# A change to a kernel

A Trainium2 kernel in Tile. Each change is traced through the code before it is run; then its result is given, and at the end why.

## The inputs

From the reference program:

~~~python
D_MODEL = 1024
BATCH = 1
SEQ = 2048
DEPTH = 1
PLE_DIM = 256
D_MIX = D_MODEL
W_GRP = D_MIX // 4
N_HEADS_GRP = 4
HEAD_DIM = W_GRP // N_HEADS_GRP
GMLP_CHUNK = 128
RGLRU_CONV = 4
RGLRU_C = 8.0
HGRN_CHUNK = 64
POOL_WINDOWS = (2, 4, 8, 16)
D_FF = 2816
FFN_CONV = 3
EPS = 1e-6
COLS_A = 2 * W_GRP
COLS_B = 2 * W_GRP
COLS_C = 4 * W_GRP
COLS_D = W_GRP
OFF_B = COLS_A
OFF_C = OFF_B + COLS_B
OFF_D = OFF_C + COLS_C
D_PROJ = OFF_D + COLS_D
kernel_name = "hymba_style_gmlp_rglru_hgrn2_pool_hybrid"
~~~

The reference program's inputs, by name, type and shape:

~~~text
x: float32 [1, 2048, 1024]
p: float32 [1, 1, 2048, 256]
norm1_g: float32 [1, 1024]
w_in: float32 [1, 1024, 2304]
a_ln_g: float32 [1, 256]
a_ln_b: float32 [1, 256]
a_ws: float32 [1, 4, 128, 128]
a_bs: float32 [1, 4, 128]
b_conv_w: float32 [1, 4, 256]
b_conv_b: float32 [1, 256]
b_wa: float32 [1, 4, 64, 64]
b_ba: float32 [1, 256]
b_wx: float32 [1, 4, 64, 64]
b_bx: float32 [1, 256]
b_lam: float32 [1, 256]
c_lb: float32 [1, 256]
c_norm_g: float32 [1, 64]
d_w: float32 [1, 4, 64, 64]
d_scale: float32 [1, 256]
w_out: float32 [1, 1024, 1024]
norm2_g: float32 [1, 1024]
w_up: float32 [1, 1024, 5632]
ffn_conv_w: float32 [1, 3, 5632]
ffn_conv_b: float32 [1, 5632]
w_down: float32 [1, 2816, 1024]
norm3_g: float32 [1, 1024]
w_pe: float32 [1, 256, 1024]
w_pg: float32 [1, 1024, 1024]
final_g: float32 [1024]
~~~

## The kernel

This version passes the check below. Parts that the changes do not touch are left out, as marked.

~~~python
import itertools
from contextlib import ExitStack
from types import SimpleNamespace
import numpy as np
import concourse.bass as bass
import concourse.tile as tile
from concourse import mybir
from concourse.masks import make_identity
from concourse._compat import with_exitstack
F32 = mybir.dt.float32
F32R = mybir.dt.float32r
BF16 = mybir.dt.bfloat16
# ... lines 13 to 16 left out
P = 128
D = 1024
KD = 8
C = 512
NT = 4
FF = 2816
NJ = FF // P
EPS = 1e-6
ZCOL = dict(f0=1280, f1=1408, q0=1024, q1=1152, xb0=512, xb1=640, d0=2048, d1=2176,
            gb0=768, gb1=896, g0=1792, g1=1920, u0=0, u1=128)
ZB = list(ZCOL)
W_Z = {n: i for i, n in enumerate(ZB)}
W_IV = 14
W_OUT = W_IV + 4
W_UP = W_OUT + 8
W_DN = W_UP + 2 * NJ
W_PG = W_DN + NJ
W_PE = W_PG + 8
W_ALL = W_PE + 2
CN = {}
_n = 0
for _name, _w in (("g1", 8), ("g2", 8), ("g3", 8), ("cw", 8), ("cb", 2), ("ba", 2), ("bx", 2), ("lam", 2),
                  ("clb", 2), ("cng", 1), ("ds", 2), ("lg", 2), ("lb", 2), ("fg", 8), ("fw", 132), ("fb", 44)):
# ... lines 40 to 45 stand in the diff
    V, S, G, T = nc.vector, nc.scalar, nc.gpsimd, nc.tensor
    NCH = x.shape[0]
    cst = ctx.enter_context(tc.tile_pool(name="cst", bufs=1))
    wp = ctx.enter_context(tc.tile_pool(name="wp", bufs=2))
    sm = ctx.enter_context(tc.tile_pool(name="sm", bufs=2))
    pm = ctx.enter_context(tc.tile_pool(name="pm", bufs=2, space=PSUM))
# ... lines 52 to 58 stand in the diff
    make_identity(nc, ident)
    mhalf = cst.tile([P, 16], F32, tag="mhalf", name="mhalf")
    G.memset(mhalf, -0.5)
    ones = cst.tile([P, P], F32, tag="ones", name="ones")
    V.memset(ones, 1.0)
    onesr = cst.tile([P, P], F32R, tag="onesr", name="onesr")
    V.tensor_copy(onesr, ones)
    def cc(name, i=0, n=1):
        return col[:, CN[name] + i:CN[name] + i + n]
    ctx.enter_context(tc.manual_schedule(engines={nc.tensor.engine}))
    order = []
    for c in range(NCH):
        order += [W_Z[n] for n in ("f0", "f1", "q0", "q1")] + [W_IV + i for i in range(4)]
        order += [W_Z[n] for n in ("xb0", "xb1", "d0")]
        order += [W_Z[n] for n in (("d1", "gb0") if c else ("gb0", "d1"))]
# ... lines 74 to 97 stand in the diff
    def w_tile(dt=F32R, name="wh"):
        return wp.tile([P, D], dt, tag=name, name=name, bufs=4)
    def w_hl(raw, parts=1, eng=None):
        hi, lo = w_tile(name="wh"), w_tile(name="wl")
        w = D // parts
        for i in range(parts):
            S.activation(hi[:, i * w:(i + 1) * w], raw[:, i * w:(i + 1) * w], AF.Copy)
        for i in range(parts):
            sl = slice(i * w, (i + 1) * w)
            (eng or V).tensor_tensor(lo[:, sl], raw[:, sl], hi[:, sl].bitcast(F32), op=ALU.subtract)
        return hi, lo
    def w_up(g, v):
        H = D // 2
        a11, a12, a21, a22 = g[:, :H], g[:, H:], v[:, :H], v[:, H:]
        x1 = w_hl(g)
        sa = hks[1].tile([P, D], F32, tag="sw", name="sa", bufs=1)
        s2, s1 = sa[:, :H], sa[:, H:]
        V.tensor_tensor(s1, a21, a22, op=ALU.add)
        V.tensor_tensor(s2, s1, a11, op=ALU.subtract)
        x2 = w_hl(sa)
        V.tensor_tensor(s2, a12, s2, op=ALU.subtract)
        V.tensor_tensor(s1, a11, a21, op=ALU.subtract)
        hl = [hks[1].tile([P, H], F32R, tag=t, name=t, bufs=1) for t in ("w5h", "w5l")]
        S.activation(hl[0], a22, AF.Copy)
        V.tensor_tensor(hl[1], a22, hl[0].bitcast(F32), op=ALU.subtract)
        x3 = w_hl(sa)
        def part(x, i):
# ... lines 125 to 135 stand in the diff
        wpos[1] += 1
    def w_load_to(n):
        while wpos[0] < len(order) and wpos[0] < n:
            w_load()
    def w_ahead(eng=None):
        def ready():
# ... lines 142 to 154 stand in the diff
    def w_take(expect):
        wpos[2] += 1
        i, hi, lo = wq.pop(0)
        assert i == expect, (i, expect)
        return hi, lo
    def hkt(name):
        return hks[0].tile([P, C], F32R, tag="hk", name=name)
    def split(src, name, eng=None, mk=None):
        mk = mk or hkt
        hi = mk(name + "h")
        S.activation(hi, src, AF.Copy)
        lo = mk(name + "l")
        (eng or G).tensor_tensor(lo, src, hi.bitcast(F32), op=ALU.subtract)
        return hi, lo
    def block_k(ps, w, hT, k, terms=((1, 0), (0, 1), (0, 0))):
        ks = slice(k * P, (k + 1) * P)
        for i, (a, b) in enumerate(terms):
            T.matmul(ps, w[a][:, ks], hT[k][b], start=(k == 0 and i == 0), stop=(k == KD - 1 and i == 2))
    def block(wi, hT):
        wh, wl = w_next(wi)
        ps = pm.tile([P, C], F32, tag="mm", name="mm")
        for k in range(KD):
# ... lines 177 to 183 stand in the diff
                f, l = first and k == 0, last and k == 1
                sl = slice(i * P, (i + 1) * P)
                if tokens:
                    wsl = slice(k * C, (k + 1) * C)
                    T.matmul(acc[i], al[:, sl], wh[:, wsl], start=f, stop=False)
                    T.matmul(acc[i], ah[:, sl], wl[:, wsl], start=False, stop=False)
                    T.matmul(acc[i], ah[:, sl], wh[:, wsl], start=False, stop=l)
                else:
                    wsl = slice(k * C + i * P, k * C + (i + 1) * P)
                    T.matmul(acc[i][:, ts], wl[:, wsl], ah, start=f, stop=False)
                    T.matmul(acc[i][:, ts], wh[:, wsl], al, start=False, stop=False)
                    T.matmul(acc[i][:, ts], wh[:, wsl], ah, start=False, stop=l)
    def acc4(n=NT):
        return [pa.tile([P, C], F32, tag="acc", name="acc") for _ in range(n)]
    def acc2():
        return [pm.tile([P, C], F32, tag="mm", name="mm") for _ in range(2)]
    banks = itertools.cycle((0, 0, 0, 0, 1, 1, 0, 0, 0, 0, 1, 1))
# ... lines 201 to 206 stand in the diff
    def n_sq(N, xb, pool=False):
        sq = N.tmp() if N.n else N.sum
        if pool:
            G.tensor_tensor(sq, xb, xb, op=ALU.mult)
        else:
            S.activation(sq, xb, AF.Square)
        if N.n:
            V.tensor_tensor(N.sum, N.sum, sq, op=ALU.add)
        N.n += 1
    def n_split(N, eng=None):
        N.hls = split(N.sum, "ns", eng, N.hl)
    def n_ss(N, whole=False, eng=None):
        nt = N.sums[0].shape[1] // P
        ps = px.tile([P, C], F32, tag="mx", name="mx")
        ms = sm.tile([P, nt], F32, tag="ms", name="ms")
        if N.hls:
            for i, t in enumerate(N.hls):
                T.matmul(ps, onesr, t, start=(i == 0), stop=(i == 1))
            dg = N.tmp().rearrange("p (a b) -> p a b", a=nt)
            V.tensor_tensor(dg, ps.rearrange("p (a b) -> p a b", a=nt),
                            ident.unsqueeze(1).broadcast_to([P, nt, P]), op=ALU.mult)
            V.tensor_reduce(ms, dg, axis=mybir.AxisListType.X, op=ALU.add)
            V.tensor_scalar(ms, ms, 1.0 / D, EPS, op0=ALU.mult, op1=ALU.add)
        else:
            for i in range(nt):
                for t in N.sums:
                    T.matmul(ps[:, i:i + 1], t[:, i * P:(i + 1) * P], ones[:, 0:1], start=(t is N.sums[0]),
                             stop=(t is N.sums[-1]))
            V.tensor_scalar(ms, ps[:, :nt], 1.0 / D, EPS, op0=ALU.mult, op1=ALU.add)
        N.r = sm.tile([P, nt], F32, tag=N.rtag, name="rs", bufs=NCH if N.rtag == "rx" else 2)
        G.tensor_tensor(N.r, ms, mhalf[:, :nt], op=ALU.pow)
        if not N.late:
            n_diag(N, whole, eng)
    def n_diag(N, whole=False, eng=None, tag="r"):
        r = N.r
        nt = r.shape[1]
        sh = [P, nt, P]
        def diag(t, e, dt):
            d = N.diag(dt)[:, :nt * P].rearrange("p (a b) -> p a b", a=nt)
            e.tensor_tensor(d, ident.unsqueeze(1).broadcast_to(sh), t.unsqueeze(2).broadcast_to(sh), op=ALU.mult)
            return d.rearrange("p a b -> p (a b)")
        if whole:
            N.d = [(ones, diag(r, V, F32))]
            return
        rh = sm.tile([P, nt], F32R, tag=tag + "h", name="rh")
        V.tensor_copy(rh, r)
        rl = sm.tile([P, nt], F32, tag=tag + "l", name="rl")
        V.tensor_tensor(rl, r, rh.bitcast(F32), op=ALU.subtract)
        N.d = [(onesr, diag(rh.bitcast(F32), V, F32R)), (onesr, diag(rl, eng or G, F32R))]
    def n_rb(N, psum=False):
        n = N.d[0][1].shape[1]
        ps = px.tile([P, C], F32, tag="mx", name="mx")[:, :n]
        for i, (o, d) in enumerate(N.d):
            T.matmul(ps, o, d, start=(i == 0), stop=(i == len(N.d) - 1))
        N.rb = ps
# ... lines 262 to 267 stand in the diff
        return a
    def n_out(N, xb, gname, k, hkt=None, eng=None):
        return split(n_gain(N, xb, gname, k), "hT", eng, hkt)
    def gained(ps, g, name):
        hi = hkt(name + "h")
        S.activation(hi, ps, AF.Identity, scale=g)
        lo = hkt(name + "l")
# ... lines 275 to 284 stand in the diff
            for i in range(4):
                t = xp.tile([P, 2, C], F32, tag="x", name="x")
                nc.sync.dma_start(t, src[c, :, 2 * i:2 * i + 2])
                xs += [t[:, 0], t[:, 1]]
            return xs
        xs0 = []
        for k in range(KD):
            if k % 2 == 0:
                t = xp.tile([P, 2, C], F32, tag="x", name="x")
            xs0.append(t[:, k % 2])
# ... lines 295 to 323 left out
        def mt(tag, name=None, shape=None, bufs=1, dt=F32):
            return m1.tile(shape or [P, 2, C], dt, tag=tag, name=name or tag, bufs=bufs)
        def half(name, shape=None, dt=F32):
            return m1.tile(shape or [P, C], dt, tag="half", name=name, bufs=3)
        def hs(h):
            return slice(h * 64, (h + 1) * 64)
        def n_new1(tag="qk"):
            sr = mt("s4", "nl", [P, 2, 16 + C])
            ta = mt("s2", "na", [P, 2, 16 + C])
            tb = mt(tag, "nb")
# ... lines 334 to 341 left out
        def c_f(st, fb, ps=None):
# ... lines 343 to 351 left out
        def c_q(st, fb, ps=None):
# ... lines 353 to 384 left out
                ps = px.tile([P, 8, 64], F32, tag="mx", name="mx")
# ... lines 386 to 419 left out
            ps = px.tile([P, C], F32, tag="mx", name="mx")
# ... lines 421 to 428 left out
                ps = pa.tile([P, 2, 2, P], F32, tag="acc", name="acc")
# ... lines 430 to 433 left out
        def c_kv(st):
            st.s = []
            for i in range(2):
                pkv = pa.tile([P, 2, 2, P], F32, tag="acc", name="acc")
# ... lines 438 to 441 left out
                for n in range(2):
                    cur = sidx[0]
# ... lines 444 to 450 left out
        def c_o(st):
# ... lines 452 to 454 left out
                pso = pa.tile([P, 2, 2, P], F32, tag="acc", name="acc")
# ... lines 456 to 466 left out
            for i in range(2):
# ... lines 468 to 479 left out
                V.tensor_reduce(ssq[:, i * 8:(i + 1) * 8], osq.rearrange("p n (h v) -> p (n h) v", v=64),
                                axis=mybir.AxisListType.X, op=ALU.add)
# ... lines 482 to 498 left out
                pst = px.tile([P, C], F32, tag="mx", name="mx")
# ... lines 500 to 518 left out
                ps = px.tile([P, 2, P], F32, tag="mx", name="mx")
# ... lines 520 to 526 left out
            ps = px.tile([P, NT, P], F32, tag="mx", name="mx")
# ... lines 528 to 569 left out
        def xor(name):
            return xp.tile([P, C], F32R, tag="xo", name=name, bufs=4)
# ... lines 572 to 600 left out
                ps = px.tile([P, C], F32, tag="mx", name="mx")
# ... lines 602 to 604 left out
                ps = pa.tile([P, C], F32, tag="acc", name="acc")
# ... lines 606 to 635 left out
        def d_in(st, fb):
# ... lines 637 to 650 left out
            lo, up = hs(0), hs(1)
# ... lines 652 to 655 left out
            first = half("first", [P, 2, 16]) if st.c == 0 else None
# ... lines 657 to 668 left out
                ps = pa.tile([P, C], F32, tag="acc", name="acc")
                bdmm(ps, 4 + fb, st.ps[fb])
                st.mix[6 + fb] = gained(ps, cc("ds", fb), "mx")
        with tc.manual_schedule(engines={nc.vector.engine, nc.scalar.engine}):
# ... lines 673 to 686 left out
            psf = [pa.tile([P, C], F32, tag="acc", name="acc") for _ in range(2)]
# ... lines 688 to 696 left out
            def kk(i):
# ... lines 698 to 710 left out
            psq = [pm.tile([P, C], F32, tag="mm", name="mm")]
# ... lines 712 to 724 left out
            psq.append(block(W_Z["q1"], u1))
            st = SimpleNamespace(c=0, h1=h1, mix=[None] * 8, gg=[])
# ... lines 727 to 733 left out
            c_q(st, 1, zs[3])
            V.tensor_copy(msk, mf)
            for h in range(4):
                G.affine_select(out=ws[:, h, :], in_=ws[:, h, :], pattern=[[1, P]], compare_op=ALU.is_ge, fill=0.0,
                                base=0, channel_multiplier=-1)
        bds = [c1.tile([P, 6 * P], F32R, tag=t, name=t) for t in ("bdh", "bdl")]
        S.activation(bds[0], bdr, AF.Copy)
# ... lines 741 to 747 stand in the diff
                for fb in range(2):
                    c_f(st, fb)
                n_ss(NX[c - 1])
                for fb in range(2):
                    c_q(st, fb)
            rest = iter([lambda i=i: c_level(st, i) for i in range(7)])
            blocks = [lambda kp=kp: iv(st, kp) for kp in range(4)]
            blocks += [lambda: b_conv(st, 0), lambda: b_conv(st, 1), lambda: d_in(st, 0)]
            for i, blk in enumerate(blocks):
                blk()
                if c or i > 1:
                    next(rest)()
# ... lines 760 to 785 left out
            more = c + 1 < NCH
            if more:
                xs = load1(x, c + 1)
# ... lines 789 to 801 left out
            NX.append(n_new(lambda: sm.tile([P, C], F32, tag="xsum", name="xsum", bufs=1), None, lambda: half("xsq"), None))
            NX[c].rtag, NX[c].late = "rx", True
            for hf in range(2):
                acc = acc4() if hf == 0 else acc2() + acc4(2)
                for i, kp in enumerate((3, 1, 2, 0)):
                    moving(acc, W_OUT + hf * 4 + kp, st.mix[2 * kp:2 * kp + 2], kp == 3, kp == 0)
                    if steps:
                        steps.pop(0)()
                for i in range(4):
                    k = hf * 4 + i
                    xo = xp.tile([P, C], F32, tag="xo", name="xo", bufs=4)
                    nc.sync.dma_start(xo, x[c, :, k])
                    V.tensor_tensor(xo, xo, acc[i], op=ALU.add)
                    nc.sync.dma_start(x1d[c, :, k], xo)
                    n_sq(NX[c], xo)
    with ExitStack() as st:
        c2 = st.enter_context(tc.tile_pool(name="c2", bufs=1, reuse_waits="tile"))
        hks.append(c2)
        st.enter_context(tc.manual_schedule(engines={nc.sync.engine}))
        NP = NCH // 2
# ... lines 822 to 837 stand in the diff
            lo = mk(name + "l", dt=F32R)
            (eng or V).tensor_tensor(lo, src, hi.bitcast(F32), op=ALU.subtract)
            return hi, lo
# ... lines 841 to 891 stand in the diff
        def prod(ps, w, h, first, last):
            for kb in range(4):
                ks = slice(kb * P, (kb + 1) * P)
                for n, (a, b) in enumerate(((1, 0), (0, 1), (0, 0))):
                    T.matmul(ps, w[a][:, ks], h[kb][b], start=(first and kb == 0 and n == 0),
# ... lines 897 to 902 stand in the diff
            for e in range(2):
                rows.append(At("cr", (P, 2 + 2 * C)))
            cg, cv = rows
            lt, rt = slice(2, 2 + C), slice(2 + C, 2 + 2 * C)
            def halo(r, e, after):
                with tc.issue_after(after.ins):
                    S.activation(r[:, :2], hal[:, 2 * j + e], AF.Copy)
            a = pm.tile([P, C], F32, tag="mm", name="mm")
            prod(a, w["A11"], ops["B11"], True, False)
            halo(cg, 0, S.activation(cg[:, lt], a, AF.Copy))
            if pend:
                pend()
            b = acc1()
            prod(b, w["A12"], ops["B21"], True, True)
            V.tensor_tensor(cg[:, lt], cg[:, lt], b, op=ALU.add)
            prod(a, w["S2"], ops["T2"], False, False)
            S.activation(cg[:, rt], a, AF.Copy)
            e = acc1()
            prod(e, w["S1"], ops["T1"], True, False)
            prod(a, w["S3"], ops["T3"], False, True)
            halo(cv, 1, S.activation(cv[:, lt], a, AF.Copy))
            V.tensor_tensor(cv[:, rt], cv[:, lt], e, op=ALU.add)
            c = acc1()
            prod(c, w["A22"], ops["T4"], True, True)
            V.tensor_tensor(cv[:, lt], cv[:, lt], c, op=ALU.add)
            def conv(r, e):
                ch = j + e * NJ
                w0, w1, w2 = (cc("fw", t * 44 + ch) for t in range(3))
                if pr + 1 < NP:
                    G.tensor_copy(hal[:, 2 * j + e], r[:, 2 * C:])
                y = At("y", (P, 2 * C))
                S.activation(y, r[:, 2:], AF.Identity, bias=cc("fb", ch), scale=w2)
                V.scalar_tensor_tensor(y, r[:, 1:1 + 2 * C], w1, y, op0=ALU.mult, op1=ALU.add)
                V.scalar_tensor_tensor(y, r[:, 0:2 * C], w0, y, op0=ALU.mult, op1=ALU.add)
                return y
            yv = conv(cv, 1)
            def finish():
                prod(e, w["S4"], ops["B22"], False, True)
                V.tensor_tensor(cg[:, rt], cg[:, rt], e, op=ALU.add)
# ... lines 942 to 980 stand in the diff
                V.scalar_tensor_tensor(a[:, e], X.xs[2 * kp + e], cc("g3", 2 * kp + e), X.N.rb, op0=ALU.mult, op1=ALU.mult)
            return halves(hl2(a, mk, name="h3"))
        def gate(xv, t, pe, sq):
            V.scalar_tensor_tensor(t, t, 1.0, pe, op0=ALU.add, op1=ALU.mult)
# ... lines 985 to 1079 stand in the diff
            ts = slice(ti * 256, ti * 256 + 256)
            sums = [NF.sum[:, ts]]
            NT_ = SimpleNamespace(sums=sums, hls=None, rbt=NF.rbt, diag=NF.diag, rtag="rs", late=False)
            def sq(xv):
                t = NF.tmp()[:, ts]
                S.activation(t, xv, AF.Square)
                if ti and i == 3:
                    sums.append(t)
                else:
                    V.tensor_tensor(sums[0], sums[0], t, op=ALU.add)
            for i in range(4):
                for k in range(KD):
                    sl = slice(i * P, (i + 1) * P)
                    for j, (a, b) in enumerate(((1, 0), (0, 1), (0, 0))):
                        T.matmul(acc[i][:, ts], wt[k][a][:, sl], h3[k][b][:, ts], start=(k == 0 and j == 0),
                                 stop=(k == KD - 1 and j == 2))
                t = tt("tg")[:, ts]
                S.activation(t, acc[i][:, ts], AF.Tanh, scale=0.5)
                gate(X.xs[4 + i][:, ts], t, pe[i][:, ts], sq)
# ... lines 1099 to 1103 left out
                if ti and i == 2:
                    fin(X, N0, range(2, 4), slice(0, 256))
            if ti == 0:
                N0 = NT_
        N = NT_
        n_ss(N, True)
        n_rb(N, True)
        fin(X, N, range(4), ts)
def layout(x, p, norm1_g, w_in, a_ln_g, a_ln_b, a_ws, a_bs, b_conv_w, b_conv_b, b_wa, b_ba, b_wx, b_bx, b_lam, c_lb,
           c_norm_g, d_w, d_scale, w_out, norm2_g, w_up, ffn_conv_w, ffn_conv_b, w_down, norm3_g, w_pe, w_pg, final_g):
    A = lambda t: np.asarray(t)
    x = A(x)[0]
    SEQ = x.shape[0]
    w_in, w_out, w_up, w_down, w_pe, w_pg = (A(t)[0] for t in (w_in, w_out, w_up, w_down, w_pe, w_pg))
    def blk(w, c0):
        return w.reshape(KD, P, -1)[:, :, c0:c0 + P].transpose(1, 0, 2).reshape(P, D)
    def mov(w, kp, c0):
        return w.reshape(-1, P, w.shape[1])[2 * kp:2 * kp + 2, :, c0:c0 + C].transpose(1, 0, 2).reshape(P, D)
    iv = np.concatenate([w_in[:, 1536:1792], w_in[:, 256:512]], axis=1)
    t = [blk(w_in, ZCOL[n]) for n in ZB]
# ... lines 1124 to 1130 stand in the diff
    def cl(v):
        return A(v).reshape(-1, P).T
    cols = np.concatenate([cl(norm1_g), cl(norm2_g), cl(norm3_g), cl(b_conv_w), cl(b_conv_b), cl(b_ba), cl(b_bx),
                           cl(b_lam), cl(c_lb), cl(np.concatenate([A(c_norm_g)[0]] * 2)), cl(d_scale), cl(a_ln_g),
                           cl(a_ln_b), cl(final_g),
                           cl(ffn_conv_w), cl(ffn_conv_b)], axis=1)
    bd = np.zeros((P, 6, P), x.dtype)
    for i, w in enumerate((b_wa, b_wx, d_w)):
        for h in range(4):
            o = 64 * (h % 2)
            bd[o:o + 64, 2 * i + h // 2, o:o + 64] = A(w)[0, h]
    wsT = A(a_ws)[0].transpose(2, 0, 1)
    bsr = np.repeat(A(a_bs)[0].reshape(2, 2, P), 64, axis=1).transpose(1, 0, 2)
    s = np.arange(P)[:, None]
    masks = np.zeros((P, 7, 64), np.float32)
    for lv in range(7):
        B = 1 << lv
        t0 = np.arange(64)
# ... lines 1149 to 1159 left out
def kernel(**inputs):
# ... lines 1161 to 1165 left out
    for name in _INS:
        a = lay[name]
        arrays[f"in_{name}_dram"] = a
        args.append(nc.dram_tensor(f"in_{name}_dram", a.shape, mybir.dt.from_np(a.dtype), kind="ExternalInput").ap())
    shape = lay["x"].shape
# ... lines 1171 to 1176 left out
~~~

## The check

Each version is built for the chip and then run in the instruction-level simulator with its race detector on. The run must end, and the outputs must be finite and agree with the reference within bounds. A version can fail by a data race, a semaphore race, a deadlock, NaN or inf, wrong values, a read of memory that it has not written, or a refusal by the build. The simulator fills memory that was never written with NaN and refuses most reads of bytes that still belong to an earlier tile. Tile gives a tile its slot at its first write; tiles of one tag take their slots in the order in which the code first writes them, while other ready work may be reordered; a deadlock over slots is found when the kernel is built.

## Change 1, to the kernel above

~~~diff
--- before.py
+++ after.py
@@ -40,6 +40,9 @@
     CN[_name] = _n
     _n += _w
 NCOL = _n
+NK = NJ // 2
+AB11, AB12, AB22, AB21, AT2, AT1 = range(6)
+DOWN = ("P1", "P6", "P7", "P5", "P3", "P4", "P2", "P2")
 @with_exitstack
 def trunk(ctx: ExitStack, tc: tile.TileContext, x, pT, wpk, cols, bd, wsT, bsr, masks, invd, out):
     nc = tc.nc
@@ -52,7 +55,7 @@
     pa = ctx.enter_context(tc.tile_pool(name="pa", bufs=4, space=PSUM))
     px = ctx.enter_context(tc.tile_pool(name="px", bufs=2, space=PSUM))
     x1d = tc.dram_tile([NCH, P, KD, C], F32, name="x1d")
-    actd = tc.dram_tile([NCH // 2, NJ, P, 2, C], F32, name="actd")
+    actd = tc.dram_tile([NK, P, 6, NCH // 2, C], F32, name="actd")
     ppd = tc.dram_tile([NCH, KD, P, C], F32, name="ppd")
     col = cst.tile([P, NCOL], F32, tag="col", name="col")
     ident = cst.tile([P, P], F32, tag="ident", name="ident")
@@ -74,24 +77,51 @@
         order += [W_Z[n] for n in ("gb1", "g0", "g1", "u0", "u1")]
         order += [W_OUT + hf * 4 + kp for hf in range(2) for kp in (3, 1, 2, 0)]
     for pr in range(NCH // 2):
-        order += [W_PE, W_PE + 1] * 2 + [("u", j) for j in range(NJ)]
-        for th in range(2):
-            order += [W_DN + hf * (NJ // 2) + kp for hf in range(2) for kp in range(NJ // 2)]
-        for th in range(2):
-            order += [W_PG + hf * 4 + kp for hf in range(2) for kp in range(4)]
+        order += [W_PE, W_PE + 1] + [("u", j + e * NK) for j in range(NK) for e in range(2)]
+    order += [(p, kk) for p in DOWN for kk in range(NK)]
+    for c in range(NCH):
+        order += [W_PG + hf * 4 + kp for hf in range(2) for kp in range(4)]
     order = order[:-4]
-    wq, wr, hks = [], [], []
+    wq, wr, hks, NX = [], [], [], []
     wpos = [0, 0, 0]
+    def w_new():
+        return wp.tile([P, D], F32, tag="wr", name="wr", bufs=3)
     def w_raw(i, parts=1):
-        raw = wp.tile([P, D], F32, tag="wr", name="wr", bufs=3)
+        raw = w_new()
         w = D // parts
         for n in range(parts):
             nc.sync.dma_start(raw[:, n * w:(n + 1) * w], wpk[i, :, n * w:(n + 1) * w])
         return raw
+    def w_part(*src):
+        raw = w_new()
+        for n, (i, h) in enumerate(src):
+            nc.sync.dma_start(raw[:, n * C:(n + 1) * C], wpk[i, :, h * C:(h + 1) * C])
+        return raw
+    def d_load(p, kk):
+        r0, r1 = W_DN + 2 * kk, W_DN + 2 * kk + 1
+        return dict(P1=lambda: [w_part((r0, 1))], P2=lambda: [w_part((r0, 0))], P4=lambda: [w_part((r1, 1))],
+                    P5=lambda: [w_raw(r1)], P7=lambda: [w_part((r0, 1), (r1, 0))],
+                    P6=lambda: [w_raw(r1), w_part((r0, 1))], P3=lambda: [w_raw(r1), w_raw(r0)])[p]()
+    def d_left(p, t):
+        a, a2 = t[0][:, :C], t[0][:, C:]
+        if p in ("P5", "P6", "P3"):
+            V.tensor_tensor(a, a, a2, op=ALU.add)
+        if p == "P7":
+            V.tensor_tensor(a, a, a2, op=ALU.subtract)
+        if p == "P6":
+            V.tensor_tensor(a, a, t[1][:, :C], op=ALU.subtract)
+        if p == "P3":
+            b = t[1][:, :C]
+            V.tensor_tensor(b, b, t[1][:, C:], op=ALU.add)
+            V.tensor_tensor(a, b, a, op=ALU.subtract)
+        hi, lo = w_tile(name="wh")[:, :C], w_tile(name="wl")[:, :C]
+        S.activation(hi, a, AF.Copy)
+        V.tensor_tensor(lo, a, hi.bitcast(F32), op=ALU.subtract)
+        return hi, lo
     def w_load(parts=1):
         e = order[wpos[0]]
         if isinstance(e, tuple):
-            wr.append([w_raw(W_UP + 2 * e[1] + i) for i in range(2)])
+            wr.append([w_raw(W_UP + 2 * e[1] + i) for i in range(2)] if e[0] == "u" else d_load(*e))
         else:
             wr.append(w_raw(e, parts))
         wpos[0] += 1
@@ -125,11 +155,15 @@
             return tuple(t[:, i * H:(i + 1) * H] for t in x)
         return dict(A11=part(x1, 0), A12=part(x1, 1), S2=part(x2, 0), S1=part(x2, 1), S4=part(x3, 0),
                     S3=part(x3, 1), A22=tuple(hl))
+    def is_up(n):
+        return n < len(order) and isinstance(order[n], tuple) and order[n][0] == "u"
     def w_split(eng=None, parts=1):
         raw = wr.pop(0)
         n = wpos[1]
-        if isinstance(order[n], tuple):
+        if is_up(n):
             wq.append((order[n], w_up(*raw), None))
+        elif isinstance(order[n], tuple):
+            wq.append((order[n],) + d_left(order[n][0], raw))
         else:
             eng = eng or (V if (order[n] >= W_IV or n < 16) and n != 5 else G)
             wq.append((order[n],) + w_hl(raw, parts, eng))
@@ -142,13 +176,13 @@
             n = wpos[1]
             if n == len(order):
                 return False
-            u = isinstance(order[n], tuple)
+            u = is_up(n)
             return n < wpos[2] + (2 if u else 3) and (not u or len(hks) > 1)
         while ready():
             w_load_to(wpos[1] + 1)
             w_split(eng)
         n = wpos[1]
-        w_load_to(n + (1 if n < len(order) and isinstance(order[n], tuple) else 2))
+        w_load_to(n + (1 if is_up(n) else 2))
     def w_next(expect):
         w_ahead()
         return w_take(expect)
@@ -177,7 +211,9 @@
             block_k(ps, (wh, wl), hT, k)
         return ps
     def moving(acc, wi, act, first, last, tokens=False, ts=slice(0, C)):
-        wh, wl = w_next(wi)
+        mul4(acc, w_next(wi), act, first, last, tokens, ts)
+    def mul4(acc, w, act, first, last, tokens=False, ts=slice(0, C)):
+        wh, wl = w
         for i in range(4):
             for k in range(2):
                 ah, al = (a[:, ts] for a in act[k])
@@ -201,6 +237,8 @@
     def acc6():
         return [(pm.tile([P, C], F32, tag="mm", name="mm") if next(banks) else
                  pa.tile([P, C], F32, tag="acc", name="acc")) for _ in range(4)]
+    def acc8():
+        return acc2() + acc4() + [px.tile([P, C], F32, tag="mx", name="mx") for _ in range(2)]
     def n_new(nsum, rb, tmp, diag, hl=None):
         t = nsum()
         return SimpleNamespace(sum=t, sums=[t], hl=hl, hls=None, rbt=rb, tmp=tmp, diag=diag, n=0, rtag="rs", late=False)
@@ -262,6 +300,14 @@
         if not psum:
             N.rb = N.rbt()[:, :n]
             S.activation(N.rb, ps, AF.Copy)
+    def rb_pair(pr, rbp, nd):
+        for i in range(2):
+            N = NX[2 * pr + i]
+            N.diag = nd
+            N.rbt = lambda i=i: rbp[:, i]
+            n_diag(N, False, V, "rx")
+            n_rb(N)
+        return rbp
     def n_gain(N, xb, gname, k):
         a = N.tmp()
         V.scalar_tensor_tensor(a, xb, cc(gname, k), N.rb, op0=ALU.mult, op1=ALU.mult)
@@ -275,10 +321,10 @@
         V.scalar_tensor_tensor(lo, ps, g, hi.bitcast(F32), op0=ALU.mult, op1=ALU.subtract)
         return hi, lo
     with ExitStack() as st:
+        m1 = st.enter_context(tc.tile_pool(name="m1", bufs=1))
         c1 = st.enter_context(tc.tile_pool(name="c1", bufs=1))
+        xp = st.enter_context(tc.tile_pool(name="xp", bufs=4))
         hk = st.enter_context(tc.tile_pool(name="hk", bufs=28))
-        xp = st.enter_context(tc.tile_pool(name="xp", bufs=4))
-        m1 = st.enter_context(tc.tile_pool(name="m1", bufs=1))
         hks.append(hk)
         def load1(src, c):
             xs = []
@@ -741,7 +787,6 @@
         G.tensor_tensor(bds[1], bdr, bds[0].bitcast(F32), op=ALU.subtract)
         carry = SimpleNamespace(hb=halo_b, hprev=hprev, hd=halo_d)
         sidx = [0]
-        NX = []
         for c in range(NCH):
             if c:
                 st = SimpleNamespace(c=c, h1=h1, mix=[None] * 8, gg=[])
@@ -822,16 +867,17 @@
         hal = c2.tile([P, 2 * NJ, 2], F32, tag="hal", name="hal")
         G.memset(hal, 0.0)
         def At(name, shape=(P, 2, C), dt=F32):
-            return c2.tile(list(shape), dt, tag="A", name=name, bufs=5)
+            return c2.tile(list(shape), dt, tag="A", name=name, bufs=6)
         def Ht(name, shape=(P, 2, C), dt=F32):
             return c2.tile(list(shape), dt, tag="hx", name=name, bufs=28)
-        def tt(name, dt=F32, tag="t", bufs=5):
+        def tt(name, dt=F32, tag="t", bufs=4):
             return c2.tile([P, C], dt, tag=tag, name=name, bufs=bufs)
+        def gt(name, dt=F32):
+            return tt(name, dt, "g", 8)
         def nd(dt):
-            return tt("nd", dt, "nd", 2)
+            return tt("nd", dt)
         def n_new2():
-            return n_new(lambda: tt("nsum", F32, "ns", 2), lambda: tt("rb", F32, "rb", 3), lambda: tt("nt"), nd,
-                         lambda name: tt(name, F32R))
+            return n_new(lambda: gt("nsum"), lambda: gt("rb"), lambda: tt("nt"), nd, lambda name: tt(name, F32R))
         def hl2(src, mk, eng=None, name="h"):
             hi = mk(name + "h", dt=F32R)
             S.activation(hi, src, AF.Copy)
@@ -841,51 +887,51 @@
         def halves(hl):
             return [tuple(t[:, i] for t in hl) for i in range(2)]
         def load_p(c):
-            raw = wp.tile([P, 2, C], F32, tag="wr", name="pr", bufs=3)
+            raw = At("pr")
             nc.sync.dma_start(raw, pT[:, :, c * C:(c + 1) * C])
-            return halves(hl2(raw, lambda name, dt: wp.tile([P, 2, C], dt, tag="w" + name[-1], name=name, bufs=4), name="p"))
-        def pe_product(c, pt):
+            hi, lo = [[gt("p", F32R) for _ in range(2)] for _ in range(2)]
+            for k in range(2):
+                S.activation(hi[k], raw[:, k], AF.Copy)
+                V.tensor_tensor(lo[k], raw[:, k], hi[k].bitcast(F32), op=ALU.subtract)
+            return list(zip(hi, lo))
+        def pe_products(pr, pts, stores):
             for hf in range(2):
-                acc = acc6()
-                moving(acc, W_PE + hf, pt, True, True)
-                for i in range(4):
-                    t = tt("pe")
-                    if i % 2:
-                        V.tensor_copy(t, acc[i])
-                    else:
+                w = w_next(W_PE + hf)
+                for e in range(2):
+                    c = 2 * pr + e
+                    acc = acc6()
+                    mul4(acc, w, pts[e], True, True)
+                    for i in range(4):
+                        t = tt("pe")
                         S.activation(t, acc[i], AF.Copy)
-                    nc.sync.dma_start(ppd[c, hf * 4 + i], t)
-        def rb_pair(pr):
-            rbp = c2.tile([P, 2, C], F32, tag="rbp", name="rbp", bufs=1)
-            for i in range(2):
-                N = NX[2 * pr + i]
-                N.diag = nd
-                N.rbt = lambda i=i: rbp[:, i]
-                n_diag(N, False, V, "rx")
-                n_rb(N)
-            return rbp
-        def h2_kb(pr, kb, rbp, ops, mk):
+                        stores.append((ppd[c, hf * 4 + i], t))
+        def flush(stores):
+            while stores:
+                nc.sync.dma_start(*stores.pop(0))
+        def h2_rows(pr, kb):
             rows = []
             for k in (kb, kb + 4):
-                r = mk("hr")
+                r = At("hr")
                 nc.sync.dma_start(r, x1d[2 * pr:2 * pr + 2, :, k].rearrange("c p t -> p c t"))
+                rows.append(r)
+            return rows
+        def h2_kb(rows, kb, rbp, ops):
+            b1, b2 = rows
+            for r, k in zip(rows, (kb, kb + 4)):
                 V.scalar_tensor_tensor(r, r, cc("g2", k), rbp, op0=ALU.mult, op1=ALU.mult)
-                rows.append(r)
-            b1, b2 = rows
             b11 = Ht("b11", dt=F32R)
             S.activation(b11[:, 0], b1[:, 0], AF.Copy)
             V.tensor_tensor(b11[:, 1], b1[:, 0], b11[:, 0].bitcast(F32), op=ALU.subtract)
             ops["B11"].append((b11[:, 0], b11[:, 1]))
             for n, o in zip(("B21", "B22"), halves(hl2(b2, Ht, V, "b2"))):
                 ops[n].append(o)
-            ta = mk("ta")
-            V.tensor_tensor(ta[:, 0], b1[:, 1], b1[:, 0], op=ALU.subtract)
+            V.tensor_tensor(b1[:, 0], b1[:, 1], b1[:, 0], op=ALU.subtract)
             V.tensor_tensor(b1[:, 1], b2[:, 1], b1[:, 1], op=ALU.subtract)
-            V.tensor_tensor(ta[:, 1], b2[:, 1], ta[:, 0], op=ALU.subtract)
-            V.tensor_tensor(b1[:, 0], b2[:, 0], ta[:, 1], op=ALU.subtract)
-            for n, o in zip(("T1", "T2"), halves(hl2(ta, Ht, V, "ta"))):
+            V.tensor_tensor(b2[:, 1], b2[:, 1], b1[:, 0], op=ALU.subtract)
+            V.tensor_tensor(b2[:, 0], b2[:, 0], b2[:, 1], op=ALU.subtract)
+            for n, o in zip(("T4", "T2"), halves(hl2(b2, Ht, V, "tb"))):
                 ops[n].append(o)
-            for n, o in zip(("T4", "T3"), halves(hl2(b1, Ht, G, "tb"))):
+            for n, o in zip(("T1", "T3"), halves(hl2(b1, Ht, V, "ta"))):
                 ops[n].append(o)
         def new_ops():
             return {n: [] for n in ("B11", "B21", "B22", "T1", "T2", "T3", "T4")}
@@ -897,6 +943,7 @@
                              stop=(last and kb == 3 and n == 2), skip_group_check=True)
         def acc1():
             return pa.tile([P, C], F32, tag="acc", name="acc")
+        t1s = {}
         def up(pr, j, ops, pend):
             w = w_next(("u", j))[0]
             rows = []
@@ -942,39 +989,113 @@
                 yg = conv(cg, 0)
                 S.activation(yg, yg, AF.Gelu_apprx_tanh)
                 V.tensor_tensor(yg, yg, yv, op=ALU.mult)
-                nc.sync.dma_start(actd[pr, j], yg.rearrange("p (a b) -> p a b", a=2))
+                kk = j % NK
+                l, r = yg[:, :C], yg[:, C:]
+                t = tt("ts")
+                if j < NK:
+                    V.tensor_tensor(t, r, l, op=ALU.subtract)
+                    t1s[kk] = t
+                    st = ((AB11, l), (AB12, r), (AT1, t))
+                else:
+                    V.tensor_tensor(t, r, t1s.pop(kk), op=ALU.subtract)
+                    st = ((AB21, l), (AB22, r), (AT2, t))
+                for o, v in st:
+                    nc.sync.dma_start(actd[kk, :, o, pr], v)
             return finish
-        def load_x(pr, th):
-            xt = []
+        def load_x(X, i):
+            t = Ht("x2")
+            nc.sync.dma_start(t, x1d[X.c, :, 2 * i:2 * i + 2])
+            X.xt.append(t)
+            X.xs += [t[:, e] for e in range(2)]
+        RIGHT = dict(P1=(AB11,), P2=(AB21,), P3=(AB22,), P4=(AB21, AT2), P5=(AT1,), P6=(AT2,), P7=(AB22, AB12))
+        def d_right(p, kk, q=None):
+            src = [At("ar") for _ in RIGHT[p]]
+            for t, o in zip(src, RIGHT[p]):
+                if q is None:
+                    nc.sync.dma_start(t, actd[kk, :, o])
+                else:
+                    nc.sync.dma_start(t[:, 0], actd[kk, :, o, q])
+            if q is None:
+                if len(src) > 1:
+                    V.tensor_tensor(src[0], src[0], src[1], op=ALU.subtract)
+                return halves(hl2(src[0], Ht, V, "a"))
+            t = Ht("a1", dt=F32R)
+            S.activation(t[:, 0], src[0][:, 0], AF.Copy)
+            V.tensor_tensor(t[:, 1], src[0][:, 0], t[:, 0].bitcast(F32), op=ALU.subtract)
+            return [(t[:, 0], t[:, 1])]
+        def d_prod(p, accs, qs, first, last, sides=()):
+            sides = list(sides)
+            for kk in range(NK):
+                cur = ahead.pop(0)
+                d_ahead()
+                w = w_next((p, kk))
+                for n, q in enumerate(qs):
+                    for i in range(4):
+                        for m, (a, b) in enumerate(((1, 0), (0, 1), (0, 0))):
+                            T.matmul(accs[q][i], w[a][:, i * P:(i + 1) * P], cur[n][b],
+                                     start=(first and kk == 0 and m == 0), stop=(last and kk == NK - 1 and m == 2),
+                                     skip_group_check=True)
+                if sides:
+                    sides.pop(0)()
+        ahead = []
+        rights = [(p, kk) for p in DOWN[:6] for kk in range(NK)] + [("P2", kk, q) for q in range(2) for kk in range(NK)]
+        rights = iter(rights)
+        def d_ahead():
+            while len(ahead) < 3:
+                e = next(rights, None)
+                if e is None:
+                    break
+                ahead.append(d_right(*e))
+        def add(X, k, ps):
+            V.tensor_tensor(X.xs[k], X.xs[k], ps, op=ALU.add)
+        def down(Xs):
+            todo = [(0, 0), (0, 1), (2, 0), (2, 1), (1, 0), (1, 1), (3, 0), (3, 1)]
+            todo += [(c, i) for i in (2, 3) for c in (0, 2, 1, 3)]
+            side = [lambda c=c, i=i: load_x(Xs[c], i) for c, i in todo]
+            d_ahead()
+            def acc():
+                a = acc8()
+                return [a[:4], a[4:]]
+            def to(a, *what):
+                for q in range(2):
+                    for i in range(4):
+                        for e, h in what:
+                            add(Xs[2 * q + e], 4 * h + i, a[q][i])
+            a = acc()
+            both = (0, 1)
+            d_prod("P1", a, both, True, False, side[:11])
+            to(a, (0, 0))
+            d_prod("P6", a, both, False, False, side[11:])
+            to(a, (1, 0))
+            d_prod("P7", a, both, False, True)
+            to(a, (0, 1), (1, 1))
+            a = acc()
+            d_prod("P5", a, both, True, False)
+            to(a, (1, 1))
+            d_prod("P3", a, both, False, True)
+            to(a, (1, 0))
+            def sums(c, ks):
+                for k in ks:
+                    n_sq(Xs[c].N, Xs[c].xs[k])
+            a = acc()
+            side = [lambda c=c, k=k: sums(c, (2 * k, 2 * k + 1)) for c in (1, 3) for k in range(4)]
+            d_prod("P4", a, both, True, True, side + [lambda: [n_split(Xs[c].N, V) for c in (1, 3)]])
+            to(a, (0, 1))
+            a = [acc4(), None]
+            side = [lambda: None, lambda: n_ss(Xs[1].N), lambda: None, lambda: n_rb(Xs[1].N),
+                    lambda: n_ss(Xs[3].N), lambda: None, lambda: n_rb(Xs[3].N), lambda: sums(0, range(4, 6)),
+                    lambda: sums(0, range(6, 8)), lambda: sums(2, range(4, 6)), lambda: sums(2, range(6, 8))]
+            d_prod("P2", a, (0,), True, True, side)
             for i in range(4):
-                t = Ht("x2")
-                nc.sync.dma_start(t, x1d[2 * pr + th, :, 2 * i:2 * i + 2])
-                xt.append(t)
-            return dict(c=2 * pr + th, xt=xt, xs=[t[:, e] for t in xt for e in range(2)])
-        def act_piece(pr, th, kp):
-            raw = At("ar")
-            nc.sync.dma_start(raw, actd[pr, 2 * kp:2 * kp + 2, :, th].rearrange("j p t -> p j t"))
-            return halves(hl2(raw, At, name="a"))
-        def stream(wi, n, piece, sides, acc=None):
-            acc = acc or acc6()
-            nxt = piece(0)
-            for kp in range(n):
-                cur, nxt = nxt, piece(kp + 1) if kp + 1 < n else None
-                moving(acc, wi + kp, cur, kp == 0, kp == n - 1)
-                for f in sides.get(kp, ()):
-                    f()
-            return acc
-        def down(pr, th, sides):
-            X = SimpleNamespace(N=n_new2())
-            sides[0].setdefault(2, []).append(lambda: X.__dict__.update(load_x(pr, th)))
-            for mh in range(2):
-                acc = stream(W_DN + mh * (NJ // 2), NJ // 2, lambda kp: act_piece(pr, th, kp), sides[mh])
-                for i in range(4):
-                    xv = X.xs[mh * 4 + i]
-                    V.tensor_tensor(xv, xv, acc[i], op=ALU.add)
-                    n_sq(X.N, xv)
-            n_split(X.N, V)
-            return X
+                add(Xs[0], i, a[0][i])
+                sums(0, (i,))
+            n_split(Xs[0].N, V)
+            a = [None, acc2() + acc4(2)]
+            d_prod("P2", a, (1,), True, True, [lambda: None] * 4 + [lambda: n_ss(Xs[0].N), lambda: None, lambda: n_rb(Xs[0].N)])
+            for i in range(4):
+                add(Xs[2], i, a[1][i])
+                sums(2, (i,))
+            n_split(Xs[2].N, V)
         def h3_piece(X, kp, mk=At):
             a = At("h3")
             for e in range(2):
@@ -985,95 +1106,86 @@
             V.scalar_tensor_tensor(xv, t, 0.5, xv, op0=ALU.mult, op1=ALU.add)
             sq(xv)
         def load_pe(X, k):
-            t = tt("pl", F32, "pl", 2)
-            nc.sync.dma_start(t, ppd[X.c, k])
+            t = At("pl")
+            for e in range(2):
+                nc.sync.dma_start(t[:, e], ppd[X.c, k + e])
             return t
-        def gates(X, mh, sides, piece=None):
-            def make(kp):
-                if kp < 2 and mh:
-                    return X.h3[kp]
-                p = h3_piece(X, kp, Ht if kp < 2 else At)
-                X.h3.append(p)
-                return p
-            if mh == 0:
-                X.h3 = []
-            acc = stream(W_PG + mh * 4, 4, piece or make, sides)
+        def stream(wi, piece, sides):
+            acc = acc6()
+            nxt = piece(0)
+            for kp in range(4):
+                cur, nxt = nxt, piece(kp + 1) if kp < 3 else None
+                moving(acc, wi + kp, cur, kp == 0, kp == 3)
+                for f in sides.get(kp, ()):
+                    f()
+            return acc
+        def gates(X, mh, sides):
+            def piece(kp):
+                if len(X.h3) <= kp:
+                    X.h3.append(h3_piece(X, kp, Ht))
+                return X.h3[kp]
+            acc = stream(W_PG + mh * 4, piece, sides)
             for i in range(4):
                 k = mh * 4 + i
+                if i % 2 == 0:
+                    pl = load_pe(X, k)
                 t = tt("tg")
                 S.activation(t, acc[i], AF.Tanh, scale=0.5)
-                gate(X.xs[k], t, load_pe(X, k), lambda xv: n_sq(X.NF, xv))
+                gate(X.xs[k], t, pl[:, i % 2], lambda xv: n_sq(X.NF, xv))
         def fin(X, N, ks, ts=slice(0, C)):
             for k in ks:
                 for e in range(2):
                     xv = X.xt[k][:, e, ts]
                     V.scalar_tensor_tensor(xv, xv, cc("fg", 2 * k + e), N.rb, op0=ALU.mult, op1=ALU.mult)
                 nc.sync.dma_start(out[X.c, :, 2 * k:2 * k + 2, ts], X.xt[k][:, :, ts])
-        ops = new_ops()
-        pend = None
+        js = [j + e * NK for j in range(NK) for e in range(2)]
         for pr in range(NP):
-            last = pr + 1 == NP
-            mk = Ht if pr else At
-            if pr == 0:
-                pts = [load_p(i) for i in range(2)]
-                for i in range(2):
-                    pe_product(i, pts[i])
-                    if i == 0:
-                        n_ss(NX[NCH - 1])
-                        rbp = rb_pair(0)
-                for kb in range(4):
-                    h2_kb(pr, kb, rbp, ops, At)
+            ops, stores = new_ops(), []
+            rows = h2_rows(pr, 0)
+            if pr:
+                pend()
             else:
-                for kb in (2, 3):
-                    h2_kb(pr, kb, rbp, ops, At)
-                pts = [load_p(2 * pr + i) for i in range(2)]
-                for i in range(2):
-                    pe_product(2 * pr + i, pts[i])
-                    if i == 0:
-                        n_ss(prev.NF)
-                        n_rb(prev.NF)
-                        fin(prev, prev.NF, range(4))
-            for j in range(NJ):
+                n_ss(NX[NCH - 1])
+            rbp = rb_pair(pr, c2.tile([P, 2, C], F32, tag="rbp", name="rbp", bufs=1), nd)
+            pts = [load_p(2 * pr + i) for i in range(2)]
+            pend = None
+            pe_products(pr, pts, stores)
+            for kb in range(4):
+                nxt = h2_rows(pr, kb + 1) if kb < 3 else None
+                h2_kb(rows, kb, rbp, ops)
+                rows = nxt
+            for j in js:
                 pend = up(pr, j, ops, pend)
-            pend()
-            pend = None
-            nops = new_ops()
-            more = not last
-            box = SimpleNamespace(rbp=None)
-            def rb_next():
-                box.rbp = rb_pair(pr + 1)
-            X0 = down(pr, 0, [{2: [rb_next], 5: [lambda: h2_kb(pr + 1, 0, box.rbp, nops, Ht)]} if more else {}, {}])
-            s = {1: [lambda: n_ss(X0.N)], 3: [lambda: n_rb(X0.N)]}
-            if more:
-                s[6] = [lambda: h2_kb(pr + 1, 1, box.rbp, nops, Ht)]
-            X1 = down(pr, 1, [s, {}])
-            X0.NF = n_new2()
-            gates(X0, 0, {1: [lambda: n_ss(X1.N)], 3: [lambda: n_rb(X1.N)]})
-            gates(X0, 1, {})
-            n_split(X0.NF, V)
-            X1.NF = n_new2()
-            s = {1: [lambda: n_ss(X0.NF)], 2: [lambda: (n_rb(X0.NF), fin(X0, X0.NF, range(4)))]}
-            if not last:
-                gates(X1, 0, s)
-                gates(X1, 1, {})
-                n_split(X1.NF, V)
-                prev, ops, rbp = X1, nops, box.rbp
-        X, NF = X1, X1.NF
-        h3, wt = [], []
-        def h3_stay(kp):
-            h3.extend(h3_piece(X, kp, Ht))
-            return h3[-2:]
+                flush(stores)
+        pend()
+        Xs = [SimpleNamespace(c=c, xt=[], xs=[], h3=[], N=n_new2()) for c in range(NCH)]
+        down(Xs)
+        P0 = None
+        for c in (1, 3, 0):
+            X = Xs[c]
+            X.NF = n_new2()
+            s = {}
+            if P0 is not None:
+                s = {1: [lambda X=P0: n_ss(X.NF)], 2: [lambda X=P0: (n_rb(X.NF), fin(X, X.NF, range(4)))]}
+            gates(X, 0, s)
+            s = {1: [lambda: n_ss(Xs[2].N)], 3: [lambda: n_rb(Xs[2].N)]} if c == 1 else {}
+            gates(X, 1, s)
+            n_split(X.NF, V)
+            P0 = X
+        X = Xs[2]
+        X.NF = NF = n_new2()
+        s = {1: [lambda: n_ss(P0.NF)], 2: [lambda: (n_rb(P0.NF), fin(P0, P0.NF, range(4)))]}
+        wt = []
         def w_stay(i):
             raw = w_raw(W_PG + 4 + i)
             wt.extend(halves(hl2(raw.rearrange("p (a b) -> p a b", a=2), Ht, V, "wt")))
         for i in range(4):
             s.setdefault(i, []).append(lambda i=i: w_stay(i))
-        gates(X, 0, s, h3_stay)
+        gates(X, 0, s)
+        h3 = [h for p in X.h3 for h in p]
         pe = []
         for i in range(2):
-            t = Ht("pe")
-            for e in range(2):
-                nc.sync.dma_start(t[:, e], ppd[X.c, 4 + 2 * i + e])
+            t = load_pe(X, 4 + 2 * i)
             pe += [t[:, 0], t[:, 1]]
         acc = acc2() + acc4(2)
         for ti in range(2):
@@ -1124,7 +1236,10 @@
     t += [mov(iv, kp, 0) for kp in range(4)]
     t += [mov(w_out, kp, hf * C) for hf in range(2) for kp in range(4)]
     t += [blk(w_up, j * P + e * FF) for j in range(NJ) for e in range(2)]
-    t += [mov(w_down, kp, hf * C) for hf in range(2) for kp in range(NJ // 2)]
+    dn = w_down.reshape(NJ, P, 2, C)
+    for kk in range(NK):
+        t += [np.concatenate([dn[kk + NK, :, 0], dn[kk, :, 0]], axis=1),
+              np.concatenate([dn[kk, :, 1], dn[kk + NK, :, 1]], axis=1)]
     t += [mov(w_pg, kp, hf * C) for hf in range(2) for kp in range(4)]
     t += [mov(w_pe, 0, hf * C) for hf in range(2)]
     wpk = np.stack(t)
~~~

### Trace

1. The hunks in order.
- Constants: NK = 11, the actd slot indices AB11..AT1, the product order DOWN.
- actd becomes [11, P, 6, 2, C] in DRAM.
- `order`: W_PE twice per pair instead of four times, ("u", j) interleaved j, j+11, 88 down entries, W_PG for 4 chunks. New `w_new`, `w_part`, `d_load`, `d_left` on tags wr, wh, wl.
- `is_up` replaces the tuple test in `w_split` and `w_ahead`; `mul4` is split from `moving`; `acc8` takes all 8 PSUM banks; `rb_pair` moves out.
- Phase 1 pools are reordered.
- c2: tag A 5→6, t 5→4, new g with 8, while nd, ns, rb and pl go.
- `load_p` uses tags A and g; `pe_products` defers its stores into `stores`, `flush` issues them; `h2_rows` is split from `h2_kb`.
- `up`'s finish writes actd with T1/T2; `down` is a Winograd scheme; gates, tail and weight layout follow.

2. Weight layout. r0 = [dn[kk+11] half 0, dn[kk] half 0] = [A12, A11]; r1 = [A21, A22]. P1 takes (r0,1) = A11, P2 A12, P4 A22, P5 A21+A22, P7 A11−A21, P6 S1−A11, and P3 (A12+A11)−(A21+A22) = S4. The block count 2·11 = 22 equals NJ, so W_PG keeps its offset.

3. Right side: T1 = r − l for j < 11, T2 = B22 − T1, since `t1s.pop(kk)` runs at j+11, the next entry of `js`. P4's right side is B21 − T2 = −T4, so adding it subtracts P4. Sums: C11 = P1+P2; C12 = (P1+P6)+(P5+P3); C21 = U3−P4; C22 = U3+P5. The `to(a, ...)` calls, with the direct `add` calls after the two P2 products, add exactly these. The algebra closes.

4. Does a read of PSUM between P1 and P6 break accumulation? P6 starts with `first=False`, and each of the 8 accumulators is a full 512-column fp32 bank. The Trainium skill's PSUM page says hardware allows a synchronised read of a partial sum in the middle of a group, and that VectorE leaves the written bits alone. This closes.

5. Is x loaded before it is added to? `todo` puts (0,0),(0,1),(2,0),(2,1) in the first four sides of P1, before `to(a, (0, 0))` touches k 0..3 of chunks 0 and 2; chunks 1 and 3 follow at sides 4..7, and the half-1 pieces finish within P6 at side 15. This closes.

6. Space in c2. Old: A 5·4104 plus 14·2048 = 49192. New: A 6·4104 plus 12·2048 = 49200, 8 bytes more, or 32 if 4104 pads to 4128. hx, rbp, sw, w5h and w5l are unchanged. The total cannot be formed, because phase 1 allocations in sm are left out. The growth is tiny.

7. Tag t and the deferred stores. `pe_products` runs 2·2·4 = 16 times `t = tt("pe")`, then `S.activation(t, acc[i], AF.Copy)` and `stores.append(...)`. Tag t has 4 slots. Each store, the last reader of its tile, is issued only by `flush(stores)`, first reached after `up(pr, js[0], ...)` returns. Can tile 5 be written before then? It needs a slot, so store 1 must have been issued. The engine that issues it is nc.sync, held to code order by `manual_schedule(engines={nc.sync.engine})`. The question becomes whether the queue can reach store 1 while activation 5 waits.

8. How far PE gets with four activations done. PE is also in code order. acc6 draws on pa (4 banks) and pm (2). Whatever the phase of `banks`, at most 6 + 4 = 10 of the 16 accumulators can start. So the matmuls with W_PE+1 (accumulators 9 to 16) cannot finish until activation 5 and later ones run.

9. The SP queue before store 1, for pr = 0, with n0 the index of W_PE.
- `w_next(W_PE)`: splits through n0+1 are done; u0's raw pair is loaded.
- `w_next(W_PE+1)`: wpos[2] = n0+1, n = n0+2 < n0+3, so u0 is split; then the u11 pair is loaded. wpos[2] becomes n0+2.
- `h2_rows` for kb 1..3: tag A has 6 slots and these rows are freed by `h2_kb`, which needs only rbp, made before `pe_products`. hx holds 7·4 = 28. No blockage here.
- `up(0)` calls `w_next(("u", 0))`: n = n0+3 < n0+4, so u11 is split, then `w_load_to(n0+5)` loads the u1 pair. Only then do up's matmuls follow, and after them `flush`.

10. Slots of wr (3). Tiles in order: PE0, PE1, u0g, u0v, u11g, u11v, u1g, u1v. u0's pair is freed by `w_up` of u0, so u11g, u11v and u1g can hold the three slots. u1v needs u11g or u11v released. u11g is read by `x1 = w_hl(g)`; u11v is read again by `V.tensor_tensor(s1, a11, a21, ...)`, which overwrites sa and so follows the x2 read of it, into a later wh tile.

11. Slots of wh (4). Tiles: PE0, PE1, u0x1, u0x2, u0x3, u11x1. u0x3 takes PE0's slot, whose matmuls (accumulators 1..8) can finish if the bank order allows. u11x1 needs one more release: PE1's (accumulators 9..16), or u0's own tiles, used by up's matmuls later on PE. By step 8 neither can happen before activation 5.

12. Is there another escape? V and S are free to reorder in phase 2, but reordering cannot make a slot. PE cannot skip forward, and the SP queue cannot skip u1v. The cycle: load u1v waits for u11's split; that waits for a wh slot; that waits for the W_PE+1 matmuls; those wait for accumulators; those wait for pe activation 5; that waits for store 1; and store 1 stands behind load u1v on SP. The old code issued each ppd store right after its copy, ahead of the up weights, so no such ring existed. The finding is a slot deadlock.

13. Remaining places. g holds 8: the two `load_p` calls take 8 and are freed by the PE products; later sums and rb tiles total 7 before NF. Tag A at the pair boundary: cg, cv, yv, two hr rows and yg make 6, which fits. hx in `down`: 16 x tiles plus up to 4 pieces of 2 make 24. No further fault surfaces.

14. Weighing. Values, DRAM ordering and PSUM use close. The ring of step 12 follows from printed counts (4 t slots against 16 held tiles, 6 banks, 3 wr, 4 wh) and code order on PE and SP, so it does not depend on the schedule of V and S. The forecast is a deadlock over slots, found when the kernel is built. The remaining doubt is how strictly SP is held to code order.

Verdict before the run: it deadlocks (chance of passing: 12 in 100).

### Result

The version deadlocked.

~~~text
DeadlockException: Deadlock detected!
Tile w5h_6471 (needed by I-6473, InstActivation from kernel.py::151) is waiting for a slot of tag 'w5h' (without tag= or offset=, a tile's tag is its name) of pool 'c2' (bufs=1); all of that tag's slots are held by w5h_6278.
Tile pe_6257 (needed by I-6258, InstActivation from kernel.py::906) is waiting for a slot of tag 't' of pool 'c2' (bufs=4); all of that tag's slots are held by pe_6221, pe_6223, pe_6225, pe_6227.
Tile wh_6458 (needed by I-6460, InstActivation from kernel.py::134) is waiting for a slot of tag 'wh' (without tag= or offset=, a tile's tag is its name) of pool 'wp' (bufs=4); all of that tag's slots are held by wh_6068, wh_6265, wh_6272, wh_6282.
Tile mm_6292 (needed by I-6306, InstMatmult from kernel.py::229) is waiting for a slot of tag 'mm' (without tag= or offset=, a tile's tag is its name) of pool 'pm' (bufs=2); all of that tag's slots are held by mm_6229, mm_6230.
Tile wr_6481 (needed by I-6482, InstDMACopy from kernel.py::93) is waiting for a slot of tag 'wr' (without tag= or offset=, a tile's tag is its name) of pool 'wp' (bufs=3); all of that tag's slots are held by wr_6286, wr_6288, wr_6479.
If the tiles on a line above must be live at the same time, raise bufs= for their tag or give some of them another tag.
  line 1287, in kernel: with tile.TileContext(nc) as tc:
~~~

## Trying a fix

Step 12 found this ring. pe_6257 waits in tag t behind pe_6221, pe_6223, pe_6225 and pe_6227; wh_6458 and wr_6481 are its weight-side waits. Each ppd store must enter the SP queue beside its copy, before later up weights; more t slots would only hide the deferral.

~~~diff
--- before.py
+++ after.py
@@ -895,5 +895,5 @@
                 V.tensor_tensor(lo[k], raw[:, k], hi[k].bitcast(F32), op=ALU.subtract)
             return list(zip(hi, lo))
-        def pe_products(pr, pts, stores):
+        def pe_products(pr, pts):
             for hf in range(2):
                 w = w_next(W_PE + hf)
@@ -905,8 +905,5 @@
                         t = tt("pe")
                         S.activation(t, acc[i], AF.Copy)
-                        stores.append((ppd[c, hf * 4 + i], t))
-        def flush(stores):
-            while stores:
-                nc.sync.dma_start(*stores.pop(0))
+                        nc.sync.dma_start(ppd[c, hf * 4 + i], t)
         def h2_rows(pr, kb):
             rows = []
@@ -1141,5 +1138,5 @@
         js = [j + e * NK for j in range(NK) for e in range(2)]
         for pr in range(NP):
-            ops, stores = new_ops(), []
+            ops = new_ops()
             rows = h2_rows(pr, 0)
             if pr:
@@ -1150,5 +1147,5 @@
             pts = [load_p(2 * pr + i) for i in range(2)]
             pend = None
-            pe_products(pr, pts, stores)
+            pe_products(pr, pts)
             for kb in range(4):
                 nxt = h2_rows(pr, kb + 1) if kb < 3 else None
@@ -1157,5 +1154,4 @@
             for j in js:
                 pend = up(pr, j, ops, pend)
-                flush(stores)
         pend()
         Xs = [SimpleNamespace(c=c, xt=[], xs=[], h3=[], N=n_new2()) for c in range(NCH)]
~~~

Each of the 16 stores now precedes the u1 pair's load, so four t slots recycle and the W_PE+1 matmuls can finish and free the wh slot that u11 needs. The h2 row loads stand behind stores that need only earlier work. Space and values do not change. The risk is a second slot ring, or a fault in the down products, that the first deadlock hid; the counts for A, g, hx and t appear to fit. Chance of passing: 70 in 100.

The patched version passed the check.

The pass (simulator; the patched version was not run on a chip) bears out that the deferral caused the deadlock, and the patch cures it. It gives up that part of the change: the row loads for kb 1 to 3 now follow the stores in the sync queue, while those for kb 0 still precede them. "must enter the SP queue beside its copy" is too strong: any point before the first `up` call breaks the ring. "more t slots would only hide the deferral" is false: 16 would break it, though the printed lines do not show whether SBUF has room for them.

## Why change 1 failed

The deciding rule is that a slot is freed by its tile's last reader, here a store on the sync queue, which `manual_schedule(engines={nc.sync.engine})` holds to code order. It comes from the code and the message. Before the change each store was issued directly after its copy, so no copied tile waited for a later weight load.

On a chip. The build stops while the instructions are being ordered, so no program exists and nothing reaches a chip.

The trace in hindsight. Steps 7 to 12 decided it. The message also lists w5h_6471, which step 12's ring leaves out (step 6 names its tag only as unchanged); it is u11 waiting for u0's tile.

Step 12 is false in one clause: "issued each ppd store right after its copy, ahead of the up weights". The old order had four `W_PE` entries per pair and then u0, u1, u2. There `w_next` of the first `W_PE` entry had u0's load issued before all 16 stores of pair 0, and `w_next` of the fourth issued u1's load before the last 4; all 16 preceded u2's load.

The result settles step 14's doubt about sync's order. The patched version keeps the algebra, PSUM use and slot counts of steps 2 to 6 and 13.

To carry over. When stores are collected in a list and issued later, count the source tag's slots against the tiles held until the first issue, and check which earlier loads on the same ordered queue wait for engines that need those slots.
